# Two-layer encoder: gated feed-forward blocks, windowed attention, pooling branch, final norm

A Trainium2 kernel in Tile, and a series of changes to it. Each change is traced through the code, then its result is given.

The kernel keeps eight [128, 512] residual blocks `xs` in SBUF and runs, per layer, a gated feed-forward block, a mixer with windowed attention and pooling, and a second feed-forward block. Every fp32 factor of a projection is split into a float32r high and low part, and TensorE adds three products per block in PSUM; most up-projections use seven block products per 2 by 2 block product. Weights are planned once as a numbered list of uses: weights are loaded into `raw` tiles and, but for the `held` pieces, split into `wh` and `wl` a few uses ahead, and `weights()` hands them out strictly in order. ScalarE makes high parts and activations, VectorE makes low parts and elementwise work, and GpSimd does pooling sums, Newton rounds and accumulating DMAs. The framework derives all semaphores from tile accesses and gives each tile a slot of its tag at its first write.

## The inputs

The reference program's inputs, by name, type and shape:

~~~text
x: float32 [1, 512, 1024]
ffn1_norm: float32 [2, 1024]
ffn1_w1: float32 [2, 1024, 2816]
ffn1_w3: float32 [2, 1024, 2816]
ffn1_w2: float32 [2, 2816, 1024]
mix_norm: float32 [2, 1024]
w_in: float32 [2, 1024, 3328]
b_gate: float32 [2, 2048]
attn_sink: float32 [2, 8]
pool_w: float32 [2, 4, 128, 128]
pool_scale: float32 [2, 512]
w_branch_attn: float32 [2, 512, 1024]
w_branch_pool: float32 [2, 512, 1024]
w_out: float32 [2, 1024, 1024]
ffn2_norm: float32 [2, 1024]
ffn2_w1: float32 [2, 1024, 2816]
ffn2_w3: float32 [2, 1024, 2816]
ffn2_w2: float32 [2, 2816, 1024]
final_norm: float32 [1024]
~~~

## The kernel

This version passes the check below.

~~~python
from contextlib import ExitStack
import numpy as np
import concourse.bass as bass
import concourse.tile as tile
from concourse import mybir
from concourse._compat import with_exitstack
F32 = mybir.dt.float32
F32R = mybir.dt.float32r
AF = mybir.ActivationFunctionType
ALU = mybir.AluOpType
AX = mybir.AxisListType
PSUM = bass.MemoryType.PSUM
P = 128
D = 1024
S = 512
DEPTH = 2
KD = D // P
NT = S // P
H = 8
HD = 64
KVH = 2
GRP = H // KVH
AW = H * HD
KVW = KVH * HD
PW = D // 2
PG = 4
POOLS = (2, 4, 8, 16)
DFF = 2816
KF = DFF // P
ROT = HD // 4
HALF = ROT // 2
WINDOW = 128
THETA = 500000.0
EPS = 1e-6
PAD = 16
HT = S // 2
ACTS = 23
PLAIN = 2
RAWS = 9
SPLITS = 4
NEG = -1e30
LEAST = -3e38
KC = 4
LEAD = 9
EARLY = 3
PORTIONS = ((0, 6), (6, 14), (14, 22))
ATT_WAIT = 4
ATT_GB = 4
WARM = 9
_COLS = {}
def _layout():
    _COLS["g1", 0] = (0, KD)
    _COLS["ident"] = (KD, P)
    at = KD + P
    for l in range(DEPTH):
        for name, n in (("g1", KD), ("gm", KD), ("g2", KD), ("bg", 2 * KD), ("ps", PG), ("sk", H)):
            if (name, l) not in _COLS:
                _COLS[name, l] = (at, n)
                at += n
    for name, n in (("cos", NT * HALF), ("sin", NT * HALF), ("ic", PG * 2 * HALF), ("mask", 3 * P)):
        _COLS[name] = (at, n)
        at += n
    return at
NCOLS = _layout()
@with_exitstack
def encoder_kernel(ctx, tc, x, vec, gfin, w1a, w3a, w2a, w_in, pool_w, w_ba, w_bp, w_out, w1b, w3b, w2b, out):
    nc = tc.nc
    cst = ctx.enter_context(tc.tile_pool(name="cst", bufs=1))
    xp = ctx.enter_context(tc.tile_pool(name="xp", bufs=1))
    act = ctx.enter_context(tc.tile_pool(name="act", bufs=ACTS))
    wp = ctx.enter_context(tc.tile_pool(name="wp", bufs=4))
    tp = ctx.enter_context(tc.tile_pool(name="tp", bufs=2))
    sm = ctx.enter_context(tc.tile_pool(name="sm", bufs=4))
    pp = ctx.enter_context(tc.tile_pool(name="pp", bufs=8, space=PSUM))
    counter = [0]
    def uniq(s):
        counter[0] += 1
        return f"{s}_{counter[0]}"
    def bank(shape=(P, 512)):
        return pp.tile(list(shape), F32, tag="bank", name=uniq("bank"))
    def big(dt=F32R):
        return act.tile([P, 1024], dt, tag="big", name=uniq("big"))
    def two(dt=F32R, pool=None):
        t = (pool or big)(dt)
        return t[:, :512], t[:, 512:]
    pending = {}
    def slot(dt=F32, key="any"):
        if key in pending:
            return pending.pop(key)
        a, pending[key] = two(dt)
        return a
    def raw_tile(dt=F32):
        return wp.tile([P, 1024], dt, tag="raw", name=uniq("raw"), bufs=RAWS)
    def tmp(dt=F32, n=512):
        return tp.tile([P, n], dt, tag="tmp", name=uniq("tmp"), bufs=8)
    def f(ap):
        return ap.bitcast(F32)
    vt = cst.tile([P, NCOLS], F32, name="vt")
    first = KD + P
    nc.scalar.dma_start(out=vt[:, :first], in_=vec[:, :first])
    ones = cst.tile([P, P], F32R, name="ones")
    nc.vector.memset(f(ones), 1.0)
    warm = sm.tile([P, 1], F32, tag="warm", name="warm", bufs=1)
    nc.scalar.activation(warm, f(ones)[:, :1], AF.Silu)
    def col(key, i=0, n=1):
        at = _COLS[key][0] + i
        return vt[:, at : at + n]
    ident = col("ident", 0, P)
    blank = tmp(F32R)
    nc.gpsimd.memset(f(blank), 0.0)
    idle = bank()
    for _ in range(WARM):
        nc.tensor.matmul(idle, lhsT=ones, rhs=blank, start=True, stop=True)
    nsk = cst.tile([P, DEPTH * H], F32, name="nsk")
    def tables():
        nc.scalar.dma_start(out=vt[:, first:], in_=vec[:, first:])
        for l in range(DEPTH):
            nc.vector.tensor_scalar(nsk[:, l * H : (l + 1) * H], col(("sk", l), 0, H), -1.0, None, ALU.mult)
    uses = []
    events = {}
    held = set()
    state = {"use": 0, "event": -LEAD}
    raws, parts, loaded = {}, {}, set()
    def event(at, fn, *args):
        events.setdefault(max(at, -LEAD), []).append((fn, args))
    def piece(parts_of):
        i = len(uses)
        uses.append(parts_of)
        event(i - 4, do_load, i, parts_of)
        event(i - 2, do_split, i)
    def load(raw, parts_of):
        for lo, hi, shape, src in parts_of:
            k, c = shape
            nc.sync.dma_start(out=raw[lo:hi, : k * c].rearrange("p (k c) -> p k c", k=k), in_=src)
    def do_load(i, parts_of):
        if i not in loaded:
            loaded.add(i)
            raws[i] = raw_tile()
            load(raws[i], parts_of)
    def do_split(i):
        if i in parts:
            return
        raw = raws.pop(i)
        k, c = uses[i][0][2]
        if i in held:
            parts[i] = [split_sb(raw[:, j * c : (j + 1) * c]) for j in range(k)]
            return
        halve(i, raw, k, c)
    def halve(i, raw, k, c):
        n = k * c
        wh = wp.tile([P, 1024], F32R, tag="wh", name=uniq("wh"), bufs=SPLITS)
        wl = wp.tile([P, 1024], F32R, tag="wl", name=uniq("wl"), bufs=SPLITS)
        nc.scalar.activation(wh[:, :n], raw[:, :n], AF.Copy)
        nc.vector.tensor_tensor(out=wl[:, :n], in0=raw[:, :n], in1=f(wh[:, :n]), op=ALU.subtract)
        parts[i] = (
            wh[:, :n].rearrange("p (k c) -> p k c", k=k),
            wl[:, :n].rearrange("p (k c) -> p k c", k=k),
        )
    def upto(i):
        while state["event"] <= i:
            for fn, args in events.pop(state["event"], []):
                fn(*args)
            state["event"] += 1
    def weights():
        i = state["use"]
        upto(i)
        state["use"] += 1
        return parts.pop(i)
    def wsrc(w, k0, kn, c0, cn):
        return [(0, P, (kn, cn), w[k0 * P : (k0 + kn) * P, c0 : c0 + cn].rearrange("(k p) c -> p k c", p=P))]
    def ksteps(k0, k1, step=KC):
        return [(k, min(step, k1 - k)) for k in range(k0, k1, step)]
    def plan_pair(w, c0, k0=0, k1=KD):
        for k, n in ksteps(k0, k1):
            piece(wsrc(w, k, n, c0, 256))
    def plan_seven(w1, w3, c0):
        i = len(uses)
        uses.extend([None] * 7)
        t = {}
        def fetch(name, w, k):
            t[name] = raw_tile()
            load(t[name], wsrc(w, k, KC, c0, 256))
        def less(out, a, b):
            if out not in t:
                t[out] = raw_tile()
            nc.vector.tensor_tensor(out=t[out], in0=t[a], in1=t[b], op=ALU.subtract)
        def plus(out, a):
            nc.gpsimd.dma_start(out=t[out], in_=t[a], accum_op=ALU.add)
        def ready(j, name):
            halve(i + j, t[name], KC, 256)
        for j in range(i - 4, i):
            if j >= 0 and uses[j] is not None:
                event(i - 8, do_load, j, uses[j])
        event(i - 8, fetch, "21", w3, 0)
        event(i - 8, fetch, "22", w3, KC)
        event(i - 7, fetch, "11", w1, 0)
        event(i - 6, fetch, "12", w1, KC)
        event(i - 5, less, "s3", "11", "21")
        event(i - 5, plus, "21", "22")
        event(i - 3, ready, 0, "11")
        event(i - 2, less, "11", "11", "21")
        event(i - 1, ready, 1, "21")
        event(i, ready, 2, "11")
        event(i, ready, 3, "12")
        event(i, plus, "12", "11")
        event(i + 2, ready, 4, "s3")
        event(i + 3, ready, 5, "12")
        event(i + 4, ready, 6, "22")
    def plan_ffn(w1, w3, w2, first, last):
        for f0, f1 in PORTIONS:
            for c in range(f0 // 2, f1 // 2):
                if c >= PLAIN or not first:
                    plan_seven(w1, w3, c * 256)
                    continue
                if first and c == 0:
                    for k, n in ksteps(0, KD, 2):
                        piece(wsrc(w1, k, n, 0, 256))
                        piece(wsrc(w3, k, n, 0, 256))
                    continue
                plan_pair(w1, c * 256)
                plan_pair(w3, c * 256)
            if last and f1 == KF:
                for k0, k1 in ((f0, f1 - KC), (f1 - KC, f1)):
                    for e in range(2):
                        for k, n in ksteps(k0, k1, 2):
                            piece(wsrc(w2, k, n, e * 512, 512))
                            if k1 == f1:
                                held.add(len(uses) - 1)
                continue
            for d in range(KD // 2):
                plan_pair(w2, d * 256, f0, f1)
    C_KV, C_P, C_GA, C_GB = AW, AW + 2 * KVW, AW + 2 * KVW + PW, AW + 2 * KVW + PW + D
    for l in range(DEPTH):
        plan_ffn(w1a[l], w3a[l], w2a[l], l == 0, False)
        wi = w_in[l]
        for k, n in ksteps(0, KD, 2):
            piece(wsrc(wi, k, n, 0, 512))
        plan_pair(wi, C_KV)
        for c in range(2):
            plan_pair(wi, C_P + 256 * c)
        for c in range(4):
            plan_pair(wi, C_GA + 256 * c)
            if c == 3:
                piece([(0, P, (PG, P), pool_w[l].rearrange("g c d -> c g d"))])
        for c in range(4):
            if c == 0:
                for e in range(ATT_GB):
                    plan_pair(wi, C_GB + 256 * e)
            if c >= ATT_GB:
                plan_pair(wi, C_GB + 256 * c)
            piece(wsrc(w_bp[l], 0, 4, 256 * c, 256))
            rows = w_ba[l].rearrange("(g r d) c -> g d r c", g=KVH, r=GRP)
            piece([(g * HD, (g + 1) * HD, (GRP, 256), rows[g][:, :, 256 * c : 256 * (c + 1)]) for g in range(KVH)])
        for c in range(4):
            plan_pair(w_out[l], 256 * c)
        plan_ffn(w1b[l], w3b[l], w2b[l], False, l == DEPTH - 1)
    def mm3(ps, lh, ll, rh, rl, start, stop):
        nc.tensor.matmul(ps, lhsT=lh, rhs=rh, start=start, stop=False)
        nc.tensor.matmul(ps, lhsT=lh, rhs=rl, start=False, stop=False)
        nc.tensor.matmul(ps, lhsT=ll, rhs=rh, start=False, stop=stop)
    def pair(us, k0=0, k1=KD, between=None):
        ps = [bank(), bank()]
        for k, n in ksteps(k0, k1):
            wh, wl = weights()
            for j in range(n):
                if between is not None:
                    between()
                uh, ul = us[k + j - k0]
                for t in range(2):
                    c = slice(t * P, (t + 1) * P)
                    first, last = k + j == k0, k + j == k1 - 1
                    mm3(ps[t], wh[:, j, c], wl[:, j, c], uh, ul, first, last)
        return ps
    def split_sb(src, hi=None, lo=None):
        if hi is None:
            hi, lo = two()
        nc.scalar.activation(hi, src, AF.Copy)
        nc.vector.tensor_tensor(out=lo, in0=src, in1=f(hi), op=ALU.subtract)
        return hi, lo
    def gained(src, g):
        hi, lo = two()
        nc.scalar.activation(hi, src, AF.Copy, scale=g)
        nc.vector.scalar_tensor_tensor(out=lo, in0=src, scalar=g, in1=f(hi), op0=ALU.mult, op1=ALU.subtract)
        return hi, lo
    class Norm:
        def __init__(self):
            self.acc = None
        def add(self, src, eng=None):
            if self.acc is None:
                self.acc = sm.tile([P, 512], F32, tag="acc", name=uniq("acc"), bufs=1)
                nc.scalar.activation(self.acc, src, AF.Square)
            else:
                sq = tmp()
                nc.scalar.activation(sq, src, AF.Square)
                (eng or nc.vector).tensor_tensor(out=self.acc, in0=self.acc, in1=sq, op=ALU.add)
        def root(self, r, total, n):
            v, t = (sm.tile([P, NT], F32, tag="newton", name=uniq("newton"), bufs=4)[:, :n] for _ in range(2))
            nc.vector.tensor_scalar(v, total, 1.0 / D, EPS, ALU.mult, ALU.add)
            whole = mybir.dt.int32
            nc.vector.tensor_scalar(t.bitcast(whole), v.bitcast(whole), 1, None, ALU.logical_shift_right)
            nc.vector.tensor_scalar(r.bitcast(whole), t.bitcast(whole), -1, 0x5F3759DF, ALU.mult, ALU.add)
            for _ in range(3):
                nc.gpsimd.tensor_tensor(out=t, in0=r, in1=r, op=ALU.mult)
                nc.gpsimd.tensor_tensor(out=t, in0=t, in1=v, op=ALU.mult)
                nc.gpsimd.tensor_scalar(t, t, -0.5, 1.5, ALU.mult, ALU.add)
                nc.gpsimd.tensor_tensor(out=r, in0=r, in1=t, op=ALU.mult)
        def last(self, r, total):
            v, t = (sm.tile([P, 1], F32, tag="newton", name=uniq("newton"), bufs=4) for _ in range(2))
            nc.vector.tensor_scalar(v, total, 1.0 / D, EPS, ALU.mult, ALU.add)
            nc.scalar.activation(t, v, AF.Sqrt)
            nc.vector.reciprocal(out=r, in_=t)
            nc.vector.tensor_tensor(out=t, in0=r, in1=r, op=ALU.mult)
            nc.vector.tensor_tensor(out=t, in0=t, in1=v, op=ALU.mult)
            nc.vector.tensor_scalar(t, t, -0.5, 1.5, ALU.mult, ALU.add)
            nc.vector.tensor_tensor(out=r, in0=r, in1=t, op=ALU.mult)
        def cols(self):
            ps = bank()
            for t in range(NT):
                c = slice(t * P, (t + 1) * P)
                nc.tensor.matmul(ps[:, t : t + 1], lhsT=self.acc[:, c], rhs=f(ones)[:, :1], start=True, stop=True)
            r = sm.tile([P, NT], F32, tag="rcol", name=uniq("rcol"), bufs=2)
            self.root(r, ps[:, :NT], NT)
            return r
        def rows(self, col):
            ps = bank()
            for t in range(NT):
                nc.tensor.transpose(ps[:, t * P : (t + 1) * P], col[:, t : t + 1].broadcast_to([P, P]), ident)
            return ps
    xs = []
    for k in range(KD):
        xs.append(xp.tile([P, 512], F32, name=f"x{k}"))
        nc.sync.dma_start(out=xs[k], in_=x[k * P : (k + 1) * P, :])
        if k % 2 == 0:
            for i in range((2, 2, 3, 3)[k // 2]):
                do_load(i, uses[i])
    def opening():
        us, norm = [], Norm()
        ps = [[bank(), bank()], [bank(), bank()]]
        for k, n in ksteps(0, KD, 2):
            for j in range(n):
                us.append(gained(xs[k + j], col(("g1", 0), k + j)))
                if j == 0:
                    upto(state["use"])
            w = [weights(), weights()]
            for j in range(n):
                norm.add(xs[k + j], nc.gpsimd)
                uh, ul = us[k + j]
                for b in range(2):
                    for t in range(2):
                        c = slice(t * P, (t + 1) * P)
                        mm3(ps[b][t], w[b][0][:, j, c], w[b][1][:, j, c], uh, ul, k + j == 0, k + j == KD - 1)
        return us, norm, ps
    def residual(k, ps, gain, half=None):
        if half is not None:
            v = tmp()
            nc.vector.tensor_tensor(out=v, in0=ps, in1=half, op=ALU.mult)
            ps = v
        nc.vector.tensor_tensor(out=xs[k], in0=ps, in1=xs[k], op=ALU.add)
        if gain is not None:
            if isinstance(nx["us"], Factors):
                nx["us"].add(k, gain)
            else:
                nx["us"].append(gained(xs[k], col(gain, k)))
            nx["norm"].add(xs[k])
    nx = {}
    def ffn(us, norm, gain, to_ffn, ups=None):
        r = None
        late = []
        def gate(p):
            ta = []
            for t in range(2):
                a = tmp()
                nc.vector.tensor_tensor(out=a, in0=p[t], in1=r, op=ALU.mult)
                nc.scalar.activation(a, a, AF.Silu)
                ta.append(a)
            return ta
        def gated(p, ta, gs):
            for t in range(2):
                nc.vector.tensor_tensor(out=ta[t], in0=p[t], in1=ta[t], op=ALU.mult)
                gs.append(split_sb(ta[t]))
        rs = {}
        def inverse():
            rs["col"] = norm.cols()
        def statistics():
            ps = norm.rows(rs["col"])
            rs["r"], rs["half"] = (sm.tile([P, 512], F32, tag=n, name=uniq(n), bufs=1) for n in ("rrow", "rhalf"))
            nc.scalar.activation(rs["r"], ps, AF.Copy)
            nc.scalar.activation(rs["half"], ps, AF.Copy, scale=0.5)
            if gain is None:
                half = sm.tile([P, NT], F32, tag="rcol", name=uniq("rcol"), bufs=2)
                nc.vector.tensor_scalar(half, rs["col"], 0.5, None, ALU.mult)
                rs["col"] = half
        factors = us if ups is None else Factors()
        if ups is not None:
            for k in range(KD):
                factors.add(k, ("g1", 0), now=False)
        def between(n):
            factors.step()
            if n == 0:
                inverse()
            if n == 1:
                statistics()
        for f0, f1 in PORTIONS:
            last = f1 == KF
            gs = []
            for c in range(f0 // 2, f1 // 2):
                if ups is None or c >= PLAIN:
                    seven(factors, gs, rs, between if ups is None and c == 0 else None)
                elif c == 0:
                    late = ups
                else:
                    pa = pair(us, between=lambda: factors.step(2, EARLY))
                    inverse()
                    statistics()
                    r = rs["r"]
                    gated(late[1], gate(late[0]), gs)
                    ta = gate(pa)
                    gated(pair(us, between=lambda: factors.step(2, EARLY)), ta, gs)
                    factors.step(len(factors.todo))
            if last and gain is None:
                for t in range(NT):
                    natural(t)
                closing(gs, f0, f1, rs["col"])
                return None, None
            if last:
                nx["us"], nx["norm"] = Factors() if to_ffn else [], Norm()
            for d in range(KD // 2):
                ps = pair(gs, f0, f1)
                for t in range(2):
                    residual(2 * d + t, ps[t], gain if last else None, rs["half"])
        return nx["us"], nx["norm"]
    class Factors:
        def __init__(self):
            self.b, self.forms, self.todo = {}, {}, []
        def add(self, k, gain, now=True):
            todo = [(self.scaled, k, t, gain) for t in range(2)]
            first, second, both = slice(0, 512), slice(512, 1024), slice(0, 1024)
            if k == 3:
                todo += [(self.less, "t1", "12", "11", both), (self.ready, "11", both), (self.ready, "t1", both)]
            if k in (5, 7):
                part = first if k == 5 else second
                todo += [(self.less, "t2", "t1", "22", part), (self.ready, "t2", part), (self.ready, "21", part)]
            self.todo += todo
            if now:
                self.step(len(self.todo))
            if k == 7:
                self.todo += [
                    (self.less, "12", "22", "12", both),
                    (self.ready, "12", both),
                    (self.ready, "22", both),
                    (self.plus, "t4", "21", "t2", both),
                    (self.ready, "t4", both),
                ]
        def step(self, n=1, least=0):
            while n and len(self.todo) > least:
                fn, *a = self.todo.pop(0)
                fn(*a)
                n -= 1
        def made(self, n):
            if n not in self.b:
                self.b[n] = big(F32)
            return self.b[n]
        def scaled(self, k, t, gain):
            j = k % KC
            nc.scalar.activation(
                self.made(f"{1 + k // KC}{1 + t}")[:, j * HT : (j + 1) * HT], xs[k][:, t * HT : (t + 1) * HT],
                AF.Copy, scale=col(gain, k),
            )
        def less(self, out, x, y, part):
            nc.vector.tensor_tensor(out=self.made(out)[:, part], in0=self.b[x][:, part], in1=self.b[y][:, part], op=ALU.subtract)
        def plus(self, out, x, y, part):
            nc.vector.tensor_tensor(out=self.made(out)[:, part], in0=self.b[x][:, part], in1=self.b[y][:, part], op=ALU.add)
        def ready(self, n, part):
            if n not in self.forms:
                self.forms[n] = (big(), big())
            hi, lo = (v[:, part] for v in self.forms[n])
            nc.scalar.activation(hi, self.b[n][:, part], AF.Copy)
            nc.vector.tensor_tensor(out=lo, in0=self.b[n][:, part], in1=f(hi), op=ALU.subtract)
        def pair_of(self, n):
            return [v.rearrange("p (k c) -> p k c", k=KC) for v in self.forms[n]]
    def seven(factors, gs, rs, between=None):
        def product(ps, b, start):
            wh, wl = weights()
            bh, bl = factors.pair_of(b)
            for k in range(KC):
                for t in range(2):
                    c = slice(t * P, (t + 1) * P)
                    o = ps[:, t * HT : (t + 1) * HT]
                    last = k == KC - 1
                    nc.tensor.matmul(
                        o, lhsT=wh[:, k, c], rhs=bh[:, k, :], start=start and k + t == 0, stop=False, skip_group_check=True
                    )
                    nc.tensor.matmul(o, lhsT=wh[:, k, c], rhs=bl[:, k, :], start=False, stop=False, skip_group_check=True)
                    nc.tensor.matmul(o, lhsT=wl[:, k, c], rhs=bh[:, k, :], start=False, stop=last, skip_group_check=True)
        def kept(ps):
            v = tmp()
            nc.scalar.activation(v, ps, AF.Copy)
            return v
        def silu(a, h):
            v = a.rearrange("p (s c) -> p s c", s=2)
            r = rs["r"][:, None, h * HT : (h + 1) * HT].broadcast_to([P, 2, HT])
            nc.vector.tensor_tensor(out=v, in0=v, in1=r, op=ALU.mult)
            nc.scalar.activation(a, a, AF.Silu)
        gh, gl = (big().rearrange("p (s h c) -> p s h c", s=2, h=2) for _ in range(2))
        def hidden(h, v):
            src, hi, lo = v.rearrange("p (s c) -> p s c", s=2), gh[:, :, h, :], gl[:, :, h, :]
            nc.scalar.activation(hi, src, AF.Copy)
            nc.vector.tensor_tensor(out=lo, in0=src, in1=f(hi), op=ALU.subtract)
        between = between or (lambda n: None)
        x, y, z = bank(), bank(), bank()
        product(x, "11", True)
        p1 = kept(x)
        between(0)
        product(y, "t1", True)
        p5 = kept(y)
        between(1)
        product(x, "t2", False)
        u2 = kept(x)
        between(2)
        product(z, "21", True)
        a1 = p1
        nc.vector.tensor_tensor(out=a1, in0=z, in1=p1, op=ALU.add)
        silu(a1, 0)
        between(3)
        product(x, "12", False)
        u3 = kept(x)
        b2 = p5
        nc.vector.tensor_tensor(out=b2, in0=u3, in1=p5, op=ALU.add)
        between(4)
        product(y, "22", False)
        a2 = u2
        nc.vector.tensor_tensor(out=a2, in0=y, in1=u2, op=ALU.add)
        silu(a2, 1)
        nc.vector.tensor_tensor(out=b2, in0=b2, in1=a2, op=ALU.mult)
        hidden(1, b2)
        product(x, "t4", False)
        nc.vector.tensor_tensor(out=a1, in0=x, in1=a1, op=ALU.mult)
        hidden(0, a1)
        for s in range(2):
            gs.append(tuple(v[:, s, :, :].rearrange("p h c -> p (h c)") for v in (gh, gl)))
    xn, gf = [], []
    def natural(t):
        halves = []
        for e in range(2):
            ps = bank()
            for k in range(KD // 2):
                nc.tensor.transpose(ps[:, k * P : (k + 1) * P], xs[e * (KD // 2) + k][:, t * P : (t + 1) * P], ident)
            v = slot(key="xn")
            nc.scalar.activation(v, ps, AF.Copy)
            halves.append(v)
        xn.append(halves)
        if t == 0:
            for e in range(2):
                v = slot(key="gf")
                nc.sync.dma_start(out=v, in_=gfin[e * 512 : (e + 1) * 512].partition_broadcast(P))
                gf.append(v)
    def closing(gs, f0, f1, half):
        ps = [[bank() for _ in range(NT)] for _ in range(2)]
        for e in range(2):
            for k, n in ksteps(f0, f1 - KC, 2):
                wh, wl = weights()
                for j in range(n):
                    gh, gl = gs[k + j - f0]
                    for t in range(NT):
                        c = slice(t * P, (t + 1) * P)
                        mm3(ps[e][t], gh[:, c], gl[:, c], wh[:, j, :], wl[:, j, :], k + j == f0, False)
        tail = []
        for e in range(2):
            tail.append([w for _ in ksteps(f1 - KC, f1, 2) for w in weights()])
        for t in range(NT):
            c = slice(t * P, (t + 1) * P)
            ss = sm.tile([P, 2], F32, tag="ss", name=uniq("ss"))
            for e in range(2):
                for k in range(KC):
                    gh, gl = gs[f1 - KC + k - f0]
                    mm3(ps[e][t], gh[:, c], gl[:, c], *tail[e][k], False, k == KC - 1)
                v = xn[t][e]
                nc.vector.scalar_tensor_tensor(out=v, in0=ps[e][t], scalar=half[:, t : t + 1], in1=v, op0=ALU.mult, op1=ALU.add)
                sq = tmp()
                nc.scalar.activation(sq, v, AF.Square, accum_out=ss[:, e : e + 1])
                nc.vector.tensor_tensor(out=v, in0=v, in1=gf[e], op=ALU.mult)
            tot, r = (sm.tile([P, 1], F32, tag=n, name=uniq(n)) for n in ("tot", "rf"))
            nc.vector.tensor_tensor(out=tot, in0=ss[:, 0:1], in1=ss[:, 1:2], op=ALU.add)
            Norm().last(r, tot)
            nc.vector.tensor_scalar(xn[t][0], xn[t][0], r, None, ALU.mult)
            nc.sync.dma_start(out=out[c, :512], in_=xn[t][0])
            nc.scalar.activation(xn[t][1], xn[t][1], AF.Copy, scale=r)
            nc.scalar.dma_start(out=out[c, 512:], in_=xn[t][1])
    def mixer(l, us, norm, gain):
        pq = [bank() for _ in range(NT)]
        for k, n in ksteps(0, KD, 2):
            wh, wl = weights()
            for j in range(n):
                uh, ul = us[k + j]
                for t in range(NT):
                    c = slice(t * P, (t + 1) * P)
                    first, last = k + j == 0, k + j == KD - 1
                    mm3(pq[t], uh[:, c], ul[:, c], wh[:, j, :], wl[:, j, :], first, last)
        rc = norm.cols()
        qn = []
        for t in range(NT):
            q = slot(key="qn")
            nc.scalar.activation(q, pq[t], AF.Copy, scale=rc[:, t : t + 1])
            qn.append(q)
        def rope(view, n, c, s):
            t1, t2 = view[:, :, :HALF], view[:, :, HALF:ROT]
            m = [sm.tile([P, 8, HALF], F32, tag="rope", name=uniq("rope"), bufs=8)[:, :n, :] for _ in range(4)]
            for o, a, b in ((m[0], t1, c), (m[1], t2, s), (m[2], t2, c), (m[3], t1, s)):
                nc.vector.tensor_tensor(out=o, in0=a, in1=b, op=ALU.mult)
            nc.vector.tensor_tensor(out=t1, in0=m[0], in1=m[1], op=ALU.subtract)
            nc.vector.tensor_tensor(out=t2, in0=m[2], in1=m[3], op=ALU.add)
        for t in range(NT):
            tabs = [col(n, t * HALF, HALF)[:, None, :].broadcast_to([P, H, HALF]) for n in ("cos", "sin")]
            rope(qn[t].rearrange("p (h d) -> p h d", h=H), H, *tabs)
        pk = [bank() for _ in range(NT)]
        for k, n in ksteps(0, KD):
            wh, wl = weights()
            for j in range(n):
                uh, ul = us[k + j]
                for t in range(NT):
                    c = slice(t * P, (t + 1) * P)
                    first, last = k + j == 0, k + j == KD - 1
                    mm3(pk[t][:, :256], uh[:, c], ul[:, c], wh[:, j, :], wl[:, j, :], first, last)
        kn = slot(key="kn")
        vs = two()
        for t in range(NT):
            c = slice(t * P, (t + 1) * P)
            nc.scalar.activation(kn[:, c], pk[t][:, :P], AF.Copy, scale=rc[:, t : t + 1])
            for g in range(KVH):
                src = pk[t][:, P + g * HD : P + (g + 1) * HD]
                hi, lo = (vs[g][:, t * P + e * HD : t * P + (e + 1) * HD] for e in (g, 1 - g))
                nc.scalar.activation(hi, src, AF.Copy, scale=rc[:, t : t + 1])
                nc.vector.scalar_tensor_tensor(
                    out=lo, in0=src, scalar=rc[:, t : t + 1], in1=f(hi), op0=ALU.mult, op1=ALU.subtract
                )
        for t in range(NT):
            kv = kn[:, t * P : (t + 1) * P].rearrange("p (g d) -> p g d", g=KVH)
            tabs = [col(n, t * HALF, HALF)[:, None, :].broadcast_to([P, KVH, HALF]) for n in ("cos", "sin")]
            rope(kv, KVH, *tabs)
        kt = [[None, None], [None, None]]
        qt = [None] * H
        def rows_of(e):
            return slice(e * HD, (e + 1) * HD)
        def turn_k():
            ps = bank()
            for t in range(NT):
                c = slice(t * P, (t + 1) * P)
                nc.tensor.transpose(ps[:, c], kn[:, c], ident)
            for g in range(KVH):
                hi, lo = kt[g] = two()
                own, rest = rows_of(g), rows_of(1 - g)
                for r in (own, rest):
                    nc.scalar.activation(hi[r, :], ps[own, :], AF.Copy)
                for r in (own, rest):
                    nc.vector.tensor_tensor(out=lo[r, :], in0=ps[own, :], in1=f(hi[own, :]), op=ALU.subtract)
        def turn_q(n):
            ps = bank()
            for t in range(NT):
                nc.tensor.transpose(ps[:, t * P : (t + 1) * P], qn[t][:, n * P : (n + 1) * P], ident)
            for e, q in enumerate(two()):
                own, rest = rows_of(e), rows_of(1 - e)
                nc.scalar.activation(q[own, :], ps[own, :], AF.Copy)
                nc.vector.tensor_tensor(out=q[rest, :], in0=ps[own, :], in1=f(q[own, :]), op=ALU.subtract)
                qt[2 * n + e] = q
        pls, wins = [], []
        def finish(n):
            for _ in range(n):
                g = len(pls)
                w = POOLS[g]
                s, a = wins.pop(0)
                o = tmp()
                nc.vector.scalar_tensor_tensor(
                    out=o, in0=s[:, PAD : PAD + S], scalar=1.0 / w, in1=a[:, PAD : PAD + S], op0=ALU.mult, op1=ALU.subtract
                )
                e = w // 2
                for side, at in ((0, 0), (1, S - e)):
                    ic = col("ic", (g * 2 + side) * HALF, e)
                    z = sm.tile([P, HALF], F32, tag="edge", name=uniq("edge"), bufs=4)[:, :e]
                    nc.vector.tensor_tensor(out=z, in0=s[:, PAD + at : PAD + at + e], in1=ic, op=ALU.mult)
                    nc.vector.tensor_tensor(out=o[:, at : at + e], in0=z, in1=a[:, PAD + at : PAD + at + e], op=ALU.subtract)
                pls.append(split_sb(o))
        for c in range(2):
            ps = pair(us)
            if c == 0:
                r = sm.tile([P, 512], F32, tag="rrow", name=uniq("rrow"), bufs=1)
                nc.scalar.activation(r, norm.rows(rc), AF.Copy)
                turn_k()
                turn_q(0)
            else:
                turn_q(2)
            for t in range(2):
                g = 2 * c + t
                w = POOLS[g]
                n = S + 2 * PAD
                a = tmp(n=n)
                nc.gpsimd.memset(a[:, :PAD], 0.0)
                nc.gpsimd.memset(a[:, PAD + S :], 0.0)
                nc.vector.tensor_tensor(out=a[:, PAD : PAD + S], in0=ps[t], in1=r, op=ALU.mult)
                s = a
                lo, hi = 1, n
                b = tmp(n=n)
                nc.gpsimd.tensor_tensor(out=b[:, lo:hi], in0=a[:, lo - 1 : hi - 1], in1=a[:, lo:hi], op=ALU.add)
                s = b
                m = 1
                while 2 * m < w:
                    lo, hi = lo + m, hi - m
                    b = tmp(n=n)
                    nc.gpsimd.tensor_tensor(out=b[:, lo:hi], in0=s[:, lo - m : hi - m], in1=s[:, lo + m : hi + m], op=ALU.add)
                    s, m = b, 2 * m
                wins.append((s, a))
            if c == 0:
                finish(2)
        offs = {1: (0, 0), 2: (0, 384), 0: (1, 0), 3: (1, 256)}
        at_h, at_l = [None] * GRP, [None] * GRP
        live = {}
        def block(s, i, at, n):
            part, o = offs[i]
            return s[part][:, o + at : o + at + n]
        def span(i):
            return max(0, i - 1), min(NT, i + 2)
        def scores(h, i):
            g = h // GRP
            if i == 0:
                live[h] = {n: sm.tile([P, NT], F32, tag=n, name=uniq(n)) for n in ("m", "nm", "den", "es")}
                live[h]["s"] = raw_tile(), tmp()
            j0, j1 = span(i)
            n = (j1 - j0) * P
            ps = bank()
            q = qt[h][:, i * P : (i + 1) * P]
            keys = slice(j0 * P, j1 * P)
            nc.tensor.matmul(ps[:, :n], lhsT=q, rhs=kt[g][0][:, keys], start=True, stop=False)
            nc.tensor.matmul(ps[:, :n], lhsT=q, rhs=kt[g][1][:, keys], start=False, stop=True)
            at = 0 if i else P
            live["max"] = nc.vector.tensor_tensor_reduce(
                out=block(live[h]["s"], i, 0, n),
                in0=ps[:, :n],
                in1=col("mask", at, n),
                scale=1.0,
                scalar=LEAST,
                op0=ALU.add,
                op1=ALU.max,
                accum_out=live[h]["m"][:, i : i + 1],
            )
            if i == NT - 1:
                softmax(h)
        def softmax(h):
            m, nm, den, es, s = (live[h][n] for n in ("m", "nm", "den", "es", "s"))
            k = l * H + h
            nc.vector.tensor_scalar(nm, m, -(HD**-0.5), nsk[:, k : k + 1], ALU.mult, ALU.min)
            for i in range(NT):
                j0, j1 = span(i)
                n = (j1 - j0) * P
                v = block(s, i, 0, n)
                nc.scalar.activation(
                    v, v, AF.Exp, bias=nm[:, i : i + 1], scale=HD**-0.5, accum_out=den[:, i : i + 1]
                )
            nc.scalar.activation(es, nm, AF.Exp, bias=col(("sk", l), h))
            nc.vector.tensor_tensor(out=den, in0=den, in1=es, op=ALU.add)
            nc.vector.reciprocal(out=den, in_=den)
            for i in range(NT):
                j0, j1 = span(i)
                v = block(s, i, 0, (j1 - j0) * P)
                nc.vector.tensor_scalar(v, v, den[:, i : i + 1], None, ALU.mult)
            live[h] = {"s": s, "pts": []}
        order = (0, 3, 1, 2)
        def turn(h, n):
            s = live[h]["s"]
            ps = bank()
            at = 0
            for j in ((0, 3), (1,), (2,))[n]:
                i0, i1 = span(j)
                for i in range(i0, i1):
                    nc.tensor.transpose(ps[:, at : at + P], block(s, i, (j - span(i)[0]) * P, P), ident)
                    at += P
            t = big()
            nc.scalar.activation(t[:, :at], ps[:, :at], AF.Copy)
            nc.vector.tensor_tensor(out=t[:, 512 : 512 + at], in0=ps[:, :at], in1=f(t[:, :at]), op=ALU.subtract)
            half = [(t[:, o : o + 256], t[:, 512 + o : 768 + o]) for o in (0, 256)] if n == 0 else [(t[:, :at], t[:, 512 : 512 + at])]
            live[h]["pts"] += half
        def values(h):
            g, i4 = divmod(h, GRP)
            pts = live.pop(h)["pts"]
            po = bank()
            for z, j in enumerate(order):
                i0, i1 = span(j)
                n = (i1 - i0) * P
                q = slice(i0 * P, i1 * P)
                c = slice(j * P, (j + 1) * P)
                ph, pl = pts[z]
                nc.tensor.matmul(po[:, q], lhsT=vs[g][:, c], rhs=ph[:, :n], start=z == 0, stop=False)
                nc.tensor.matmul(po[:, q], lhsT=vs[g][:, c], rhs=pl[:, :n], start=False, stop=z == NT - 1)
            if at_h[i4] is None:
                at_h[i4], at_l[i4] = two(F32R, raw_tile)
            rows, rest = (slice(e * HD, (e + 1) * HD) for e in (g, 1 - g))
            o = tmp()[rows, :]
            nc.scalar.activation(o, po[rest, :], AF.Copy)
            nc.vector.tensor_tensor(out=o, in0=po[rows, :], in1=o, op=ALU.add)
            live["out"] = nc.scalar.activation(at_h[i4][rows, :], o, AF.Copy)
            nc.vector.tensor_tensor(out=at_l[i4][rows, :], in0=o, in1=f(at_h[i4][rows, :]), op=ALU.subtract)
        heads = [g * GRP + i for i in range(GRP) for g in range(KVH)]
        steps = []
        for n in range(H + 2):
            if n in (2, 3):
                steps.append((turn_q, 2 * n - 3))
            if n < H:
                steps += [(scores, heads[n], i) for i in range(NT)]
            if 0 <= n - 2 < H:
                steps.append((values, heads[n - 2]))
            if 0 <= n - 1 < H:
                steps += [(turn, heads[n - 1], z) for z in range(3)]
        total, slots, done = len(steps), (4 + ATT_GB) * KD - ATT_WAIT, [-ATT_WAIT, 0]
        def attend():
            done[0] += 1
            while done[1] * slots < done[0] * total and done[1] < total:
                fn, *a = steps[done[1]]
                fn(*a)
                done[1] += 1
        mix = []
        gates = []
        for c in range(4):
            ps = pair(us, between=attend)
            for t in range(2):
                y = slot(key="y")
                nc.vector.tensor_tensor(out=y, in0=ps[t], in1=r, op=ALU.mult)
                gates.append(y)
            if c in (1, 2):
                with tc.issue_after(live["max"].ins):
                    finish(1)
            if c == 3:
                wh, wl = weights()
                for g in range(PG):
                    ps = bank()
                    mm3(ps, wh[:, g, :], wl[:, g, :], pls[g][0], pls[g][1], True, True)
                    mix.append(gained(ps, col(("ps", l), g)))
        def gate_b(between=None):
            for p in pair(us, between=between):
                a = slot(key="gb")
                nc.vector.tensor_tensor(out=a, in0=p, in1=r, op=ALU.mult)
                gbs.append(a)
        gbs = []
        for _ in range(ATT_GB):
            gate_b(attend)
        zs = []
        for c in range(4):
            if c >= ATT_GB:
                gate_b()
            with tc.issue_after(live["out"].ins):
                for t in range(2):
                    k = 2 * c + t
                    nc.scalar.activation(gbs[k], gbs[k], AF.Sigmoid, bias=col(("bg", l), KD + k))
                    nc.scalar.activation(gates[k], gates[k], AF.Sigmoid, bias=col(("bg", l), k))
            yp = pair(mix, 0, 4)
            for t in range(2):
                nc.vector.tensor_tensor(out=gbs[2 * c + t], in0=yp[t], in1=gbs[2 * c + t], op=ALU.mult)
            ya = pair(list(zip(at_h, at_l)), 0, 4)
            for t in range(2):
                a = gates[2 * c + t]
                nc.vector.tensor_tensor(out=a, in0=ya[t], in1=a, op=ALU.mult)
                nc.vector.tensor_tensor(out=a, in0=a, in1=gbs[2 * c + t], op=ALU.add)
                zs.append(split_sb(a))
        nx["us"], nx["norm"] = Factors(), Norm()
        for c in range(4):
            ps = pair(zs)
            for t in range(2):
                residual(2 * c + t, ps[t], gain)
        return nx["us"], nx["norm"]
    us, norm, ups = opening()
    tables()
    for l in range(DEPTH):
        us, norm = ffn(us, norm, ("gm", l), False, ups)
        ups = None
        us, norm = mixer(l, us, norm, ("g2", l))
        us, norm = ffn(us, norm, ("g1", l + 1) if l + 1 < DEPTH else None, True)
_WEIGHTS = [
    "ffn1_w1", "ffn1_w3", "ffn1_w2", "w_in", "pool_w", "w_branch_attn", "w_branch_pool", "w_out", "ffn2_w1", "ffn2_w3", "ffn2_w2",
]
def _tables():
    freq = np.float32(1.0) / (np.float32(THETA) ** (np.arange(0, ROT, 2, dtype=np.float32) / np.float32(ROT)))
    ang = np.arange(S, dtype=np.float32)[:, None] * freq[None, :]
    fold = lambda a: a.reshape(NT, P, HALF).transpose(1, 0, 2).reshape(P, NT * HALF)
    ic = np.ones((PG, 2, HALF), np.float32)
    t = np.arange(S)
    for g, w in enumerate(POOLS):
        cnt = np.clip(t + w // 2, 0, S) - np.clip(t - w // 2, 0, S)
        ic[g, 0, : w // 2] = 1.0 / cnt[: w // 2]
        ic[g, 1, : w // 2] = 1.0 / cnt[S - w // 2 :]
    q = np.arange(P)[:, None]
    k = np.arange(3 * P)[None, :] - P
    mask = np.where(np.abs(q - k) <= WINDOW, 0.0, NEG)
    rows = np.broadcast_to(ic.reshape(1, -1), (P, PG * 2 * HALF))
    return [a.astype(np.float32) for a in (fold(np.cos(ang)), fold(np.sin(ang)), rows, mask)]
def kernel(**inputs):
    import concourse.bacc as _bacc
    import concourse.tile as _tile
    from concourse.bass_utils import run_bass_kernel_spmd as _run
    a = {k: np.ascontiguousarray(v) for k, v in inputs.items()}
    fold = lambda v: v.reshape(-1, P).T
    cols = [fold(a["ffn1_norm"][0]), np.eye(P, dtype=np.float32)]
    for l in range(DEPTH):
        cols += [fold(a["ffn1_norm"][l])] if l else []
        cols += [fold(a[n][l]) for n in ("mix_norm", "ffn2_norm", "b_gate", "pool_scale")]
        cols.append(np.broadcast_to(a["attn_sink"][l][None, :], (P, H)))
    vec = np.ascontiguousarray(np.concatenate(cols + _tables(), axis=1))
    send = {"x": np.ascontiguousarray(a["x"].reshape(S, D).T), "vec": vec, "gfin": a["final_norm"]}
    send.update({n: a[n] for n in _WEIGHTS})
    nc = _bacc.Bacc("TRN2", target_bir_lowering=False, num_devices=1)
    arrays, args = {}, []
    for name, v in send.items():
        arrays[f"in_{name}_dram"] = v
        args.append(nc.dram_tensor(f"in_{name}_dram", v.shape, mybir.dt.from_np(v.dtype), kind="ExternalInput").ap())
    args.append(nc.dram_tensor("out_0_dram", (S, D), F32, kind="ExternalOutput").ap())
    with _tile.TileContext(nc) as tc:
        encoder_kernel(tc, *args)
    r = _run(nc, [arrays], core_ids=[0])
    return r.results[0]["out_0_dram"].reshape(1, S, D)
~~~

## The check

Each version is built for the chip and then run in the instruction-level simulator with its race detector on. The run must end, and the outputs must be finite and agree with the reference within bounds. A version can fail by a data race (a PSUM bank conflict among them), a semaphore race, a deadlock, NaN or inf, wrong values, a read of memory that it has not written, or a refusal by the build. The simulator fills memory that was never written with NaN and refuses most reads of bytes that still belong to an earlier tile. Tile gives a tile its slot at its first write; tiles of one tag take their slots in the order in which the code first writes them, while other ready work may be reordered; a deadlock over slots is found when the kernel is built.

## Change 1, to the kernel above

~~~diff
--- before.py
+++ after.py
@@ -173,6 +173,11 @@
     def plan_pair(w, c0, k0=0, k1=KD):
         for k, n in ksteps(k0, k1):
             piece(wsrc(w, k, n, c0, 256))
+    def plan_outs(w, k0):
+        for d in range(KD // 2 - 1):
+            plan_pair(w, d * 256, k0, k0 + KD)
+        for k in (KD - 2, KD - 1):
+            piece(wsrc(w, k0, KD, k * P, P))
     def plan_seven(w1, w3, c0):
         i = len(uses)
         uses.extend([None] * 7)
@@ -200,11 +205,11 @@
         event(i - 3, ready, 0, "11")
         event(i - 2, less, "11", "11", "21")
         event(i - 1, ready, 1, "21")
-        event(i, ready, 2, "11")
+        event(i - 1, ready, 2, "11")
+        event(i - 1, plus, "11", "12")
         event(i, ready, 3, "12")
-        event(i, plus, "12", "11")
         event(i + 2, ready, 4, "s3")
-        event(i + 3, ready, 5, "12")
+        event(i + 3, ready, 5, "11")
         event(i + 4, ready, 6, "22")
     def plan_ffn(w1, w3, w2, first, last):
         for f0, f1 in PORTIONS:
@@ -226,6 +231,9 @@
                             piece(wsrc(w2, k, n, e * 512, 512))
                             if k1 == f1:
                                 held.add(len(uses) - 1)
+                continue
+            if f1 == KF:
+                plan_outs(w2, f0)
                 continue
             for d in range(KD // 2):
                 plan_pair(w2, d * 256, f0, f1)
@@ -251,8 +259,7 @@
             piece(wsrc(w_bp[l], 0, 4, 256 * c, 256))
             rows = w_ba[l].rearrange("(g r d) c -> g d r c", g=KVH, r=GRP)
             piece([(g * HD, (g + 1) * HD, (GRP, 256), rows[g][:, :, 256 * c : 256 * (c + 1)]) for g in range(KVH)])
-        for c in range(4):
-            plan_pair(w_out[l], 256 * c)
+        plan_outs(w_out[l], 0)
         plan_ffn(w1b[l], w3b[l], w2b[l], False, l == DEPTH - 1)
     def mm3(ps, lh, ll, rh, rl, start, stop):
         nc.tensor.matmul(ps, lhsT=lh, rhs=rh, start=start, stop=False)
@@ -271,6 +278,17 @@
                     first, last = k + j == k0, k + j == k1 - 1
                     mm3(ps[t], wh[:, j, c], wl[:, j, c], uh, ul, first, last)
         return ps
+    def outs(us, gain, half=None):
+        for d in range(KD // 2 - 1):
+            ps = pair(us)
+            for t in range(2):
+                residual(2 * d + t, ps[t], gain, half)
+        for k in (KD - 2, KD - 1):
+            ps = bank()
+            wh, wl = weights()
+            for j, (uh, ul) in enumerate(us):
+                mm3(ps, wh[:, j, :], wl[:, j, :], uh, ul, j == 0, j == KD - 1)
+            residual(k, ps, gain, half)
     def split_sb(src, hi=None, lo=None):
         if hi is None:
             hi, lo = two()
@@ -424,21 +442,23 @@
                 return None, None
             if last:
                 nx["us"], nx["norm"] = Factors() if to_ffn else [], Norm()
+                outs(gs, gain, rs["half"])
+                continue
             for d in range(KD // 2):
                 ps = pair(gs, f0, f1)
                 for t in range(2):
-                    residual(2 * d + t, ps[t], gain if last else None, rs["half"])
+                    residual(2 * d + t, ps[t], None, rs["half"])
         return nx["us"], nx["norm"]
     class Factors:
         def __init__(self):
             self.b, self.forms, self.todo = {}, {}, []
         def add(self, k, gain, now=True):
             todo = [(self.scaled, k, t, gain) for t in range(2)]
-            first, second, both = slice(0, 512), slice(512, 1024), slice(0, 1024)
+            first, both = slice(0, 512), slice(0, 1024)
             if k == 3:
                 todo += [(self.less, "t1", "12", "11", both), (self.ready, "11", both), (self.ready, "t1", both)]
-            if k in (5, 7):
-                part = first if k == 5 else second
+            if k in (5, 6, 7):
+                part = first if k == 5 else slice((k % KC) * HT, (k % KC + 1) * HT)
                 todo += [(self.less, "t2", "t1", "22", part), (self.ready, "t2", part), (self.ready, "21", part)]
             self.todo += todo
             if now:
@@ -859,10 +879,7 @@
                 nc.vector.tensor_tensor(out=a, in0=a, in1=gbs[2 * c + t], op=ALU.add)
                 zs.append(split_sb(a))
         nx["us"], nx["norm"] = Factors(), Norm()
-        for c in range(4):
-            ps = pair(zs)
-            for t in range(2):
-                residual(2 * c + t, ps[t], gain)
+        outs(zs, gain)
         return nx["us"], nx["norm"]
     us, norm, ups = opening()
     tables()
~~~

This change plans and consumes the eight output blocks through `plan_outs` and `outs`, with the last two blocks singly, redirects an accumulate in `plan_seven` into `"11"`, and splits the `t2` and `"21"` work per block. Two things are to be checked: whether pieces leave `weights()` in the order and shapes `outs` expects, and whether `"11"` is halved for product 2 before `plus` overwrites it.

`plan_outs` lays down three `plan_pair` calls, two pieces of 4 by 256 each, then two pieces of `KD` by `P`: eight pieces of 1024 columns, the width of a `raw` tile. `outs` runs `pair(us)` three times with two `weights()` calls each, then calls `weights()` once for block 6 and once for block 7, using 128 columns per `wh[:, j, :]`. `gs` of portion (14, 22) and `zs` both have eight entries. Pieces and consumers match one by one, and eight uses replace eight, so later indices stand. In `add`, `t2` and `"21"` are covered by 0:512, 512:768 and 768:1024, each queued after `scaled` for its columns.

At `i - 1` the event list holds `ready` 2 before `plus`. `halve` reads `"11"` on ScalarE and VectorE, and the accumulate writes the same tile, so the tracked dependency holds the DMA until both reads are done. `"12"` is only read after its load, so `ready` 3 at `i` still finds plain weights. At `i + 3` `"11"` holds the sum that product 5 needs. `"11"` and `"12"` swap their last reads, `i` and `i + 3`, so no more `raw` slots are needed, and pieces `i + 1` and `i + 2`, both halved at `i - 1`, take the `wh` and `wl` slots of `i - 3` and `i - 2`, whose matmuls are already issued.

Verdict: it passes the check.

Result: the version passed the check.

## Change 2, to the kernel above

~~~diff
--- before.py
+++ after.py
@@ -293,39 +293,38 @@
                 sq = tmp()
                 nc.scalar.activation(sq, src, AF.Square)
                 (eng or nc.vector).tensor_tensor(out=self.acc, in0=self.acc, in1=sq, op=ALU.add)
+        def split(self):
+            self.h, self.l = tmp(F32R), tmp(F32R)
+            split_sb(self.acc, self.h, self.l)
         def root(self, r, total, n):
-            v, t = (sm.tile([P, NT], F32, tag="newton", name=uniq("newton"), bufs=4)[:, :n] for _ in range(2))
+            v, s, t = tmp()[:, :n], tmp()[:, :n], tmp()[:, :n]
             nc.vector.tensor_scalar(v, total, 1.0 / D, EPS, ALU.mult, ALU.add)
-            whole = mybir.dt.int32
-            nc.vector.tensor_scalar(t.bitcast(whole), v.bitcast(whole), 1, None, ALU.logical_shift_right)
-            nc.vector.tensor_scalar(r.bitcast(whole), t.bitcast(whole), -1, 0x5F3759DF, ALU.mult, ALU.add)
-            for _ in range(3):
-                nc.gpsimd.tensor_tensor(out=t, in0=r, in1=r, op=ALU.mult)
-                nc.gpsimd.tensor_tensor(out=t, in0=t, in1=v, op=ALU.mult)
-                nc.gpsimd.tensor_scalar(t, t, -0.5, 1.5, ALU.mult, ALU.add)
-                nc.gpsimd.tensor_tensor(out=r, in0=r, in1=t, op=ALU.mult)
-        def last(self, r, total):
-            v, t = (sm.tile([P, 1], F32, tag="newton", name=uniq("newton"), bufs=4) for _ in range(2))
-            nc.vector.tensor_scalar(v, total, 1.0 / D, EPS, ALU.mult, ALU.add)
-            nc.scalar.activation(t, v, AF.Sqrt)
-            nc.vector.reciprocal(out=r, in_=t)
+            if n == S:
+                nc.scalar.activation(s, v, AF.Ln)
+                nc.scalar.activation(r, s, AF.Exp, scale=-0.5)
+            else:
+                nc.scalar.activation(s, v, AF.Sqrt)
+                nc.vector.reciprocal(out=r, in_=s)
             nc.vector.tensor_tensor(out=t, in0=r, in1=r, op=ALU.mult)
             nc.vector.tensor_tensor(out=t, in0=t, in1=v, op=ALU.mult)
             nc.vector.tensor_scalar(t, t, -0.5, 1.5, ALU.mult, ALU.add)
             nc.vector.tensor_tensor(out=r, in0=r, in1=t, op=ALU.mult)
+        def rows(self):
+            ps = bank()
+            nc.tensor.matmul(ps, lhsT=ones, rhs=self.h, start=True, stop=False)
+            nc.tensor.matmul(ps, lhsT=ones, rhs=self.l, start=False, stop=True)
+            r = sm.tile([P, 512], F32, tag="rrow", name=uniq("rrow"), bufs=1)
+            self.root(r, ps, 512)
+            return r
         def cols(self):
             ps = bank()
             for t in range(NT):
                 c = slice(t * P, (t + 1) * P)
-                nc.tensor.matmul(ps[:, t : t + 1], lhsT=self.acc[:, c], rhs=f(ones)[:, :1], start=True, stop=True)
+                nc.tensor.matmul(ps[:, 2 * t : 2 * t + 2], lhsT=self.h[:, c], rhs=ones[:, :2], start=True, stop=False)
+                nc.tensor.matmul(ps[:, 2 * t : 2 * t + 2], lhsT=self.l[:, c], rhs=ones[:, :2], start=False, stop=True)
             r = sm.tile([P, NT], F32, tag="rcol", name=uniq("rcol"), bufs=2)
-            self.root(r, ps[:, :NT], NT)
+            self.root(r, ps[:, : 2 * NT].rearrange("p (t e) -> p t e", e=2)[:, :, 0], NT)
             return r
-        def rows(self, col):
-            ps = bank()
-            for t in range(NT):
-                nc.tensor.transpose(ps[:, t * P : (t + 1) * P], col[:, t : t + 1].broadcast_to([P, P]), ident)
-            return ps
     xs = []
     for k in range(KD):
         xs.append(xp.tile([P, 512], F32, name=f"x{k}"))
@@ -379,17 +378,13 @@
                 nc.vector.tensor_tensor(out=ta[t], in0=p[t], in1=ta[t], op=ALU.mult)
                 gs.append(split_sb(ta[t]))
         rs = {}
-        def inverse():
-            rs["col"] = norm.cols()
         def statistics():
-            ps = norm.rows(rs["col"])
-            rs["r"], rs["half"] = (sm.tile([P, 512], F32, tag=n, name=uniq(n), bufs=1) for n in ("rrow", "rhalf"))
-            nc.scalar.activation(rs["r"], ps, AF.Copy)
-            nc.scalar.activation(rs["half"], ps, AF.Copy, scale=0.5)
+            rs["r"] = norm.rows()
+            rs["half"] = sm.tile([P, 512], F32, tag="rhalf", name=uniq("rhalf"), bufs=1)
+            nc.vector.tensor_scalar(rs["half"], rs["r"], 0.5, None, ALU.mult)
             if gain is None:
-                half = sm.tile([P, NT], F32, tag="rcol", name=uniq("rcol"), bufs=2)
-                nc.vector.tensor_scalar(half, rs["col"], 0.5, None, ALU.mult)
-                rs["col"] = half
+                rs["col"] = norm.cols()
+                nc.vector.tensor_scalar(rs["col"], rs["col"], 0.5, None, ALU.mult)
         factors = us if ups is None else Factors()
         if ups is not None:
             for k in range(KD):
@@ -397,7 +392,7 @@
         def between(n):
             factors.step()
             if n == 0:
-                inverse()
+                norm.split()
             if n == 1:
                 statistics()
         for f0, f1 in PORTIONS:
@@ -410,7 +405,7 @@
                     late = ups
                 else:
                     pa = pair(us, between=lambda: factors.step(2, EARLY))
-                    inverse()
+                    norm.split()
                     statistics()
                     r = rs["r"]
                     gated(late[1], gate(late[0]), gs)
@@ -581,12 +576,13 @@
                 nc.vector.tensor_tensor(out=v, in0=v, in1=gf[e], op=ALU.mult)
             tot, r = (sm.tile([P, 1], F32, tag=n, name=uniq(n)) for n in ("tot", "rf"))
             nc.vector.tensor_tensor(out=tot, in0=ss[:, 0:1], in1=ss[:, 1:2], op=ALU.add)
-            Norm().last(r, tot)
+            Norm().root(r, tot, 1)
             nc.vector.tensor_scalar(xn[t][0], xn[t][0], r, None, ALU.mult)
             nc.sync.dma_start(out=out[c, :512], in_=xn[t][0])
             nc.scalar.activation(xn[t][1], xn[t][1], AF.Copy, scale=r)
             nc.scalar.dma_start(out=out[c, 512:], in_=xn[t][1])
     def mixer(l, us, norm, gain):
+        norm.split()
         pq = [bank() for _ in range(NT)]
         for k, n in ksteps(0, KD, 2):
             wh, wl = weights()
@@ -682,8 +678,7 @@
         for c in range(2):
             ps = pair(us)
             if c == 0:
-                r = sm.tile([P, 512], F32, tag="rrow", name=uniq("rrow"), bufs=1)
-                nc.scalar.activation(r, norm.rows(rc), AF.Copy)
+                r = norm.rows()
                 turn_k()
                 turn_q(0)
             else:
~~~

This change computes the norm statistics from a two-part float32r split of `acc` by matmuls with `ones`, and takes inverse roots with activations plus one Newton step. Two things are to be checked: whether `self.h`, `self.l` and `root`'s temporaries fit the eight `tmp` slots until their last reads, and whether the column-pair groups in `cols` keep their sums while sharing one bank.

`split` takes two `tmp` tiles and `root` three. In `ffn` the split comes in `between(0)`, with `p1` held, and `statistics` in `between(1)`, after `p5`: `p1`, `p5`, `h`, `l`, `v`, `s`, `t` are seven of eight. `root` reads its own three for the last time before it returns, so when `gain is None` the call in `cols` reuses their slots and seven stands. The first `ffn` holds five there. In `mixer`, `h` and `l` last from the first line to `rows` in the pooling loop, with `root` beside them: five, since `rope` draws on `sm`. No first write waits for a reader behind it.

`cols` writes eight columns of one bank. Per pair, the `self.h` matmul has `start=True` and the `self.l` matmul `start=False`. The Trainium skill's page "PSUM — Partial Sum Buffer" says a start clears the bank's written-bits but leaves its data. Accesses to the bank are serialized in code order, so pair `t` has received both matmuls before pair `t + 1` clears. Every sum survives, and `[:, :, 0]` reads four columns into the four of `v`.

Verdict: it passes the check.

Result: the version passed the check.

## Change 3, on top of change 2

~~~diff
--- before.py
+++ after.py
@@ -803,10 +803,13 @@
                 steps.append((values, heads[n - 2]))
             if 0 <= n - 1 < H:
                 steps += [(turn, heads[n - 1], z) for z in range(3)]
-        total, slots, done = len(steps), (4 + ATT_GB) * KD - ATT_WAIT, [-ATT_WAIT, 0]
+        total, slots, done = len(steps), (4 + ATT_GB) * KD - 2 * ATT_WAIT, [0, 0]
         def attend():
             done[0] += 1
-            while done[1] * slots < done[0] * total and done[1] < total:
+            at = done[0] - 2 * ATT_WAIT
+            if done[0] == ATT_WAIT:
+                turn_k()
+            while done[1] * slots < at * total and done[1] < total:
                 fn, *a = steps[done[1]]
                 fn(*a)
                 done[1] += 1
~~~

This change calls `turn_k` from `attend` at its fourth call, leaves the earlier call in place, and starts the attention steps four calls later. Two things are to be checked: whether `kn` and the second pair of `kt` tiles fit the `big` slots and are complete before `scores` reads them, and whether the new `slots` and `at` still run all `steps` before the outputs are used.

At `attend` call 4 the `big` tiles with readers still to come are eight for `us`, two for `qn`, one each for `kn` and `vs`, two for `qt` and two for `pls`: 16. The earlier `kt` pair is read only inside its own `turn_k`, so the new pair makes 18 of 23. `kn` has no writer after `rope`, and both row halves of `hi` and `lo` are filled. Steps begin at `at` = 1, call 9, so every `scores` finds the new pair and waits for its writes. In layer 0 the third `y` tile later finds 23 held; two are `qn`, freed by `turn_q(3)`'s transposes, which write a PSUM bank and need no `big` slot. `pls[3]` takes the second of these; the last `turn` tile of head 4 waits for the tile of `qt[4]` and `qt[5]`, freed by the `scores` of head 5, and the tile of `turn_q(3)` waits for `values` of head 4, and neither of these steps needs a `big` slot.

`total` is 32 + 24 + 8 + 2 = 66 and `slots` is 64 - 8 = 56. Four gate pairs and four `gate_b` pairs make 64 calls; at the last, `at` is 56 and the loop runs to step 66. The output loop uses `at_h`, `at_l` and `live["out"]` after that. After call 16 ten steps have run, so `live["max"]` exists for `finish(1)`.

Verdict: it passes the check.

Result: the version passed the check.

## Change 4, to the kernel above

~~~diff
--- before.py
+++ after.py
@@ -200,11 +200,11 @@
         event(i - 3, ready, 0, "11")
         event(i - 2, less, "11", "11", "21")
         event(i - 1, ready, 1, "21")
-        event(i, ready, 2, "11")
+        event(i - 1, ready, 2, "11")
+        event(i - 1, plus, "11", "12")
         event(i, ready, 3, "12")
-        event(i, plus, "12", "11")
         event(i + 2, ready, 4, "s3")
-        event(i + 3, ready, 5, "12")
+        event(i + 3, ready, 5, "11")
         event(i + 4, ready, 6, "22")
     def plan_ffn(w1, w3, w2, first, last):
         for f0, f1 in PORTIONS:
~~~

This change halves `"11"` for product 2 one event earlier and accumulates `"12"` into `"11"` instead of the reverse, so product 5 reads `"11"`. Two things are to be checked: whether the four `wh` and `wl` slots suffice when products 1 and 2 are both halved at `i - 1`, and whether `"11"` holds the intended sum at `i + 3` with its old value already halved.

The events of a use run at the latest inside its `weights()` call, before its matmuls are issued. Piece `i` is halved at `i - 3`, pieces `i + 1` and `i + 2` at `i - 1`, piece `i + 3` at `i`, and pieces `i + 4` to `i + 6` at `i + 2` to `i + 4`. With `SPLITS = 4`, the tiles for `i + 1` and `i + 2` take the slots of pieces `i - 3` and `i - 2`, whose matmuls are already issued and need nothing newer. Held then are `i - 1`, `i`, `i + 1` and `i + 2`: four. At `i`, piece `i + 3` follows `i - 1` into its slot. Four slots suffice.

At `i - 2`, `less` turns `"11"` into its difference with `"21"`. At `i - 1` the list has `ready` 2, then `plus`, whose DMA writes `"11"` and therefore waits for both reads by `halve`. `"12"` is read but not written after its load, so `ready` 3 halves the plain weights. `"11"` and `"12"` swap their last reads, `i` and `i + 3`, so no more `raw` slots are needed. Addition gives the same sum in either destination, and `ready` 5 at `i + 3` reads it from `"11"` after the accumulate.

Verdict: it passes the check.

Result: the version passed the check.

## Change 5, on top of change 2

~~~diff
--- before.py
+++ after.py
@@ -200,11 +200,11 @@
         event(i - 3, ready, 0, "11")
         event(i - 2, less, "11", "11", "21")
         event(i - 1, ready, 1, "21")
-        event(i, ready, 2, "11")
+        event(i - 1, ready, 2, "11")
+        event(i - 1, plus, "11", "12")
         event(i, ready, 3, "12")
-        event(i, plus, "12", "11")
         event(i + 2, ready, 4, "s3")
-        event(i + 3, ready, 5, "12")
+        event(i + 3, ready, 5, "11")
         event(i + 4, ready, 6, "22")
     def plan_ffn(w1, w3, w2, first, last):
         for f0, f1 in PORTIONS:
~~~

This change swaps source and destination of the second accumulate in `plan_seven`, issuing it at `i - 1` after an earlier `ready` of `"11"`, with product 5 taken from `"11"`. Two things are to be checked: whether the longer life of `"11"` fits the nine `raw` slots alongside the next group's fetches, and whether a `wh` and `wl` slot is free for product 2 at `i - 1`.

The `raw` tiles of a group are now held as follows: `"21"` from `i - 8` to `i - 1`, `"22"` from `i - 8` to `i + 4`, `"11"` from `i - 7` to `i + 3`, `"12"` from `i - 6` to `i`, `"s3"` from `i - 5` to `i + 2`. A following group at `i + 7` takes two at `i - 1`, then one each at `i`, `i + 1` and `i + 2`. The counts are 7 at `i - 1`, 7 at `i`, 7 at `i + 1` and 8 at `i + 2`, when `"s3"` has its last read. After plain pieces, `i - 8` sees five unsplit tiles and two fetches, again 7. Nine slots cover the peak of eight.

At `i - 1` the matmuls of use `i - 2` are already issued. Pieces `i + 1` and `i + 2` take the `wh` and `wl` slots of `i - 3` and `i - 2`, leaving `i - 1` and `i` untouched: four of four. `ready` 2 reads the difference in `"11"` before `plus` writes it, and the tracked dependency keeps that order. `"12"` stays plain for `ready` 3, and product 5 receives the sum.

Verdict: it passes the check.

Result: the version passed the check.

## Change 6, on top of change 2

~~~diff
--- before.py
+++ after.py
@@ -233,6 +233,8 @@
     for l in range(DEPTH):
         plan_ffn(w1a[l], w3a[l], w2a[l], l == 0, False)
         wi = w_in[l]
+        for c in range(2):
+            plan_pair(wi, C_P + 256 * c)
         for k, n in ksteps(0, KD, 2):
             piece(wsrc(wi, k, n, 0, 512))
         plan_pair(wi, C_KV)
~~~

This change adds two `plan_pair` calls over the `C_P` columns of `w_in` ahead of the query pieces in each layer's plan, keeping the existing ones. Two things are to be checked: whether `weights()` hands the query loop of `mixer` pieces of the width that `pq` needs, and whether every planned piece has a matching consumer, so that later uses stay aligned with `uses`.

`plan_pair` appends two pieces of shape (4, 256), so the added loop places four of them right behind the first feed-forward block's pieces. `weights()` returns `parts.pop(i)` for the running `state["use"]`; nothing but the position names a piece. `opening` and the first `ffn` consume exactly what was planned for that block, and the next `weights()` call is the query loop's in `mixer`. It receives an added piece viewed as four blocks of 256 columns. The loop passes `wh[:, j, :]`, 256 columns, as the moving operand, while `pq[t]` is a full `bank()` of 512 columns. The first matmul in `mm3`, in layer 0, has an output twice as wide as its `rhs`, and the build stops there.

The pooling loop calls `pair(us)` twice and so takes four pieces, which the kept `plan_pair` lines over `C_P` already supply. The four added pieces have no consumer, so every later use would be read four places early, and eight after layer 1's plan. The query loop is the first consumer behind the insertion, so the misalignment shows there first.

Verdict: the build refuses it.

Result: the version was refused by the build.

~~~text
AssertionError: matmul output free dimension mismatch: expected 256 (rhs free dimension), but got 512
  line 910, in kernel: encoder_kernel(tc, *args)
  line 869, in encoder_kernel: us, norm = mixer(l, us, norm, ("g2", l))
  line 596, in mixer: mm3(pq[t], uh[:, c], ul[:, c], wh[:, j, :], wl[:, j, :], first, last)
  line 260, in mm3: nc.tensor.matmul(ps, lhsT=lh, rhs=rh, start=start, stop=False)
~~~
